# A change to a kernel

A Trainium2 kernel in Tile. Each change is traced through the code before it is run; then its result is given, and at the end why.

## The inputs

From the reference program:

~~~python
D_MODEL = 1024
BATCH = 1
SEQ = 1024
DEPTH = 1
RWKV_HEADS = 8
RWKV_HD = 64
RWKV_W = RWKV_HEADS * RWKV_HD
DECAY_LORA = 64
ICLR_LORA = 64
VRES_LORA = 32
GATE_LORA = 128
LNX_EPS = 64e-5
SB_HEADS = 8
SB_HD = 64
SB_W = SB_HEADS * SB_HD
SB_BLOCK = 128
MEM_LEN = 256
MEM_HEADS = 4
MEM_HD = 128
MEM_W = MEM_HEADS * MEM_HD
N_BRANCH = 3
BRANCH_W = 512
D_FF = 2816
CONV_W = 3
NORM_EPS = 1e-6
RWKV_SPLITS = (RWKV_W, RWKV_W, RWKV_W, DECAY_LORA, ICLR_LORA, GATE_LORA)
RWKV_COLS = sum(RWKV_SPLITS)
IN_COLS = RWKV_COLS + 3 * SB_W + MEM_W + N_BRANCH * D_MODEL
kernel_name = "hybrid_rwkv7_stickbreak_memxattn_convffn"
~~~

The reference program's inputs, by name, type and shape:

~~~text
x: float32 [1, 1024, 1024]
mem: float32 [1, 256, 1024]
norm1_g: float32 [1, 1024]
w_in: float32 [1, 1024, 6912]
shift_mu: float32 [1, 1792]
decay_w0: float32 [1, 512]
decay_w2: float32 [1, 64, 512]
iclr_a0: float32 [1, 512]
iclr_a2: float32 [1, 64, 512]
gate_g2: float32 [1, 128, 512]
k_k: float32 [1, 512]
k_a: float32 [1, 512]
r_k: float32 [1, 8, 64]
lnx_g: float32 [1, 512]
lnx_b: float32 [1, 512]
vres_v0: float32 [0, 512]
vres_v1: float32 [0, 512, 32]
vres_v2: float32 [0, 32, 512]
sb_q_norm_g: float32 [1, 64]
sb_k_norm_g: float32 [1, 64]
mem_norm_g: float32 [1, 1024]
w_mem_kv: float32 [1, 1024, 1024]
mem_q_norm_g: float32 [1, 128]
mem_k_norm_g: float32 [1, 128]
w_branch: float32 [1, 3, 512, 1024]
w_out: float32 [1, 1024, 1024]
norm2_g: float32 [1, 1024]
w_up: float32 [1, 1024, 5632]
conv_w: float32 [1, 3, 5632]
conv_b: float32 [1, 5632]
w_down: float32 [1, 2816, 1024]
~~~

## The kernel

This version passes the check below. Parts that the changes do not touch are left out, as marked.

~~~python
import itertools
import math
from contextlib import ExitStack
import numpy as np
import concourse.bass as bass
import concourse.tile as tile
from concourse import mybir
from concourse._compat import with_exitstack
F32 = mybir.dt.float32
F32R = mybir.dt.float32r
BF16 = mybir.dt.bfloat16
AF = mybir.ActivationFunctionType
ALU = mybir.AluOpType
AX = mybir.AxisListType
T = 1024
D = 1024
C = 64
NC = T // C
NG = NC // 2
FF = 2816
NF = FF // 128
MEM = 256
SBD = 64
OFF = 19.4
EXPM = math.exp(-0.5)
PCOLS = {}
_n = 0
for _name, _w in (
    ("g1", 8), ("mu", 14), ("w0", 4), ("a0", 4), ("k_k", 4), ("k_a", 4), ("r_k", 4),
    ("lnx_g", 4), ("lnx_b", 4), ("sbq", 1), ("sbk", 1), ("memg", 8), ("memq", 1),
    ("memk", 1), ("g2", 8), ("cw0", 44), ("cw1", 44), ("cw2", 44), ("cb", 44),
):
    PCOLS[_name] = (_n, _w)
    _n += _w
NPAR = _n
KON = {}
_n = 0
for _name, _w in (("ident", 128), ("blk", 128), ("ones", 128), ("mm", 128), ("ind", 2), ("sb", 128)):
    KON[_name] = (_n, _w)
    _n += _w
NKON = _n
class Trunk:
    def __init__(self, ctx, tc, I, out, dbg=None):
        self.ctx, self.tc, self.nc, self.I, self.out = ctx, tc, tc.nc, I, out
        self.dbg = dbg or {}
        self.uid = 0
    def nm(self, s):
        self.uid += 1
        return f"{s}_{self.uid}"
    def t4(self, tag="w4", dt=F32, n=1024):
        return self.pool_w.tile([128, n], dt, name=self.nm(tag), tag=tag, bufs=self.bufs_w[tag])
    def ps(self, tag="g"):
        return self.pool_ps.tile([128, 512], F32, name=self.nm(tag), tag=tag, bufs=self.bufs_p[tag])
    def small(self, tag, shape, dt=F32, bufs=2):
        return self.pool_s.tile(shape, dt, name=self.nm(tag), tag=tag, bufs=bufs)
    def par(self, name, i=0, n=1):
        o, _ = PCOLS[name]
        return self.params[:, o + i : o + i + n]
    def split_w(self, src):
        nc = self.nc
        raw = self.pool_wt.tile([128, 1024], F32, name=self.nm("wr"), tag="wr", bufs=2)
        nc.sync.dma_start(raw, src)
        hi = self.pool_wt.tile([128, 1024], F32R, name=self.nm("wh"), tag="wh", bufs=2)
        lo = self.pool_wt.tile([128, 1024], F32R, name=self.nm("wl"), tag="wl", bufs=2)
        nc.scalar.activation(hi, raw, AF.Copy)
        nc.gpsimd.tensor_tensor(lo, raw, hi.bitcast(F32), ALU.subtract)
        return hi, lo
    def mm3(self, outs, w, x, first, last):
        for pi, (a, b) in enumerate(((0, 0), (0, 1), (1, 0))):
            for h, o in enumerate(outs):
                self.nc.tensor.matmul(o, w[a], x[b][h], start=(first and pi == 0), stop=(last and pi == 2))
    def proj(self, src):
        w = self.split_w(src)
        out = [self.ps("mm"), self.ps("mm")]
        for k in range(8):
            ks = slice(k * 128, (k + 1) * 128)
            self.mm3(out, [a[:, ks] for a in w], self.xin(k), k == 0, k == 7)
        return out
    def transpose(self, out, in_):
        n = in_.shape[0]
        self.nc.tensor.transpose(out, in_, self.ident[:n, :n])
    def setup(self):
        nc, tc = self.nc, self.tc
        E = self.ctx.enter_context
        self.pool_c = E(tc.tile_pool(name="const", bufs=1))
        self.bufs_p = {"mm": 4, "g": 4}
        self.pool_ps = E(tc.tile_pool(name="psum", bufs=4, space=bass.MemoryType.PSUM))
        self.pool_d = E(tc.tile_pool(name="dram", bufs=1, space=bass.MemoryType.DRAM))
        self.pool_wt = E(tc.tile_pool(name="weights", bufs=2))
        self.pool_s = E(tc.tile_pool(name="small", bufs=2))
        self.kon = self.pool_c.tile([128, NKON], F32, name="kon")
        nc.sync.dma_start(self.kon, self.I["kon"])
        self.params = self.pool_c.tile([128, NPAR], F32, name="params")
        nc.sync.dma_start(self.params, self.I["params"])
        def kon(n):
            o, w = KON[n]
            return self.kon[:, o : o + w]
        self.ident, self.blk, self.ones = kon("ident"), kon("blk"), kon("ones")
        self.mm_mask, self.ind = kon("mm"), kon("ind")
        self.identb = self.pool_c.tile([128, 128], BF16, name="identb")
        nc.vector.tensor_copy(self.identb, self.ident)
        self.sbmask = self.pool_c.tile([128, 128], BF16, name="sbmask")
        nc.vector.tensor_scalar(self.sbmask, kon("sb"), -1e30, None, ALU.mult)
        self.half = self.pool_c.tile([128, 64], F32, name="half")
        nc.vector.memset(self.half, -0.5)
        self.offs = self.pool_c.tile([128, 2], F32, name="offs")
        nc.vector.memset(self.offs[:, 0:1], OFF)
        nc.vector.memset(self.offs[:, 1:2], -OFF)
        self.omm = self.pool_c.tile([128, 14], F32, name="omm")
        nc.vector.tensor_scalar(self.omm, self.par("mu", 0, 14), -1.0, 1.0, ALU.mult, ALU.add)
        self.omka = self.pool_c.tile([128, 4], F32, name="omka")
        nc.vector.tensor_scalar(self.omka, self.par("k_a", 0, 4), -1.0, 1.0, ALU.mult, ALU.add)
        self.scr = self.pool_d.tile([4, NG, 128, 1024], F32, name="scr")
        self.mad = self.pool_d.tile([128, 64, 64], F32, name="mad")
        self.vd = self.pool_d.tile([4, NG, 128, 128], F32, name="vd")
        self.td = self.pool_d.tile([4, NG, 64, 256], F32, name="td")
        self.yd = self.pool_d.tile([3, 4, 128, 1024], F32, name="yd")
        self.mrd = self.pool_d.tile([8, 128, 1024], F32, name="mrd")
        self.gsd = self.pool_d.tile([3, 8, 128, 1024], F32, name="gsd")
        self.x2d = self.pool_d.tile([8, 128, 1024], F32, name="x2d")
        self.khd = self.pool_d.tile([128, 1024], F32, name="khd")
        self.vmd = self.pool_d.tile([128, 1024], F32, name="vmd")
        self.ggd = self.pool_d.tile([4, 2, 128, 1024], F32, name="ggd")
    def rsqrt(self, out, ss, n, scale, eps):
        nc = self.nc
        t = self.small("rs", [128, 16])
        nc.vector.tensor_scalar(t[:, :n], ss, scale, eps, ALU.mult, ALU.add)
        nc.gpsimd.tensor_tensor(out, t[:, :n], self.half[:, :n], ALU.pow)
    def load_x(self):
        nc = self.nc
        self.xhi, self.xlo, sqs = [], [], []
        for k in range(8):
            raw = self.t4("at")
            nc.sync.dma_start(raw[:, :1024], self.I["xT"][k * 128 : (k + 1) * 128, :])
            hi = self.pool_x.tile([128, 1024], F32R, name=f"xhi{k}")
            lo = self.pool_x.tile([128, 1024], F32R, name=f"xlo{k}")
            sq = self.t4("qk")
            nc.scalar.activation(hi, raw[:, :1024], AF.Copy, scale=self.par("g1", k))
            nc.vector.scalar_tensor_tensor(lo, raw[:, :1024], self.par("g1", k), hi.bitcast(F32), ALU.mult, ALU.subtract)
            nc.scalar.activation(sq[:, :1024], raw[:, :1024], AF.Square)
            self.xhi.append(hi)
            self.xlo.append(lo)
            sqs.append(sq)
        self.xin = lambda k: [[t[k][:, h * 512 : (h + 1) * 512] for h in range(2)] for t in (self.xhi, self.xlo)]
        pst = self.ps("g")
        for j in range(8):
            for k in range(8):
                nc.tensor.matmul(pst[:, j : j + 1], sqs[k][:, j * 128 : (j + 1) * 128], self.ones[:, 0:1], start=(k == 0), stop=(k == 7))
        self.rsc = self.pool_c.tile([128, 8], F32, name="rsc")
        self.rsqrt(self.rsc, pst[:, :8], 8, 1.0 / D, 1e-6)
        self.rbc = self.pool_x.tile([128, 1024], F32, name="rbc")
        ex = self.t4("at")
        for j in range(8):
            nc.scalar.activation(ex[:, j * 128 : (j + 1) * 128], self.ones, AF.Copy, scale=self.rsc[:, j : j + 1])
        for h in range(2):
            pt = self.ps("g")
            for j in range(4):
                self.transpose(pt[:, j * 128 : (j + 1) * 128], ex[:, (h * 4 + j) * 128 : (h * 4 + j + 1) * 128])
            nc.scalar.activation(self.rbc[:, h * 512 : (h + 1) * 512], pt, AF.Copy)
    def shifted(self, ti, tag="w4"):
        nc = self.nc
        pp = self.proj(self.I["w_in"][ti])
        pr = self.t4(n=1026)
        nc.vector.memset(pr[:, 0:1], 0.0)
        for h in range(2):
            nc.vector.tensor_tensor(pr[:, 1 + h * 512 : 1 + (h + 1) * 512], pp[h], self.rbc[:, h * 512 : (h + 1) * 512], ALU.mult)
        tmp = self.t4()
        nc.scalar.activation(tmp[:, :1024], pr[:, 0:1024], AF.Copy, scale=self.par("mu", ti))
        out = self.t4(tag, n=1024)
        nc.vector.scalar_tensor_tensor(out[:, :1024], pr[:, 1:1025], self.omm[:, ti : ti + 1], tmp[:, :1024], ALU.mult, ALU.add)
        return out
    def bcast_heads(self, f, tag="w4"):
        nc = self.nc
        ex = self.t4(tag)
# ... lines 175 to 179 left out
        for h in range(2):
            pt = self.ps("g")
            for j in range(4):
                self.transpose(pt[:, j * 128 : (j + 1) * 128], ex[:, (h * 4 + j) * 128 : (h * 4 + j + 1) * 128])
            out.append(pt)
        return out
    def head_ss(self, sq):
        nc = self.nc
        pst = self.ps("g")
        for j in range(8):
            nc.tensor.matmul(pst[:, 2 * j : 2 * j + 2], sq[:, j * 128 : (j + 1) * 128], self.ind, start=True, stop=True)
        return pst[:, :16]
    def c8(self, x):
        return x.rearrange("p (c s) -> p c s", c=8)
    def spill(self, p, h, o, src):
        self.nc.sync.dma_start(
            self.scr[p, h * 4 : h * 4 + 4, :, o : o + 256].rearrange("g q c -> q g c"),
            src[:, :1024].rearrange("q (g c) -> q g c", g=4),
        )
    def rwkv_lora(self):
        nc = self.nc
        self.lora = self.t4("A", n=1024)
        nc.sync.dma_start(self.lora, self.I["lora"])
        self.seg = self.t4("A", n=1024)
        nc.sync.dma_start(self.seg, self.I["seg"])
        self.wa = self.shifted(12, tag="A")
        nc.scalar.activation(self.wa[0:64, :1024], self.wa[0:64, :1024], AF.Tanh)
        self.sg = self.shifted(13, tag="A")
        nc.scalar.activation(self.sg[:, :1024], self.sg[:, :1024], AF.Sigmoid)
    def rwkv_proj(self, p, out):
        for i in range(3):
            out.append(self.shifted((4, 0, 8)[i] + p, tag="at"))
            yield
    def rwkv_prep(self, p, krv):
        nc = self.nc
        k, r, v = krv
        lora, wa = self.lora, self.wa
        cs = slice(p * 128, (p + 1) * 128)
        halves = [slice(0, 512), slice(512, 1024)]
        a, g = self.t4("qk"), self.t4("qk")
        for hs in halves:
            pa = self.ps("g")
            nc.tensor.matmul(pa, lora[64:128, cs], wa[64:128, hs], start=True, stop=True)
            nc.scalar.activation(a[:, hs], pa, AF.Sigmoid, bias=self.par("a0", p))
        for hs in halves:
            pgh = self.ps("g")
            nc.tensor.matmul(pgh, lora[:, 512 + p * 128 : 512 + (p + 1) * 128], self.sg[:, hs], start=True, stop=True)
            nc.scalar.activation(g[:, hs], pgh, AF.Copy)
        kp = self.t4("qk")
        nc.scalar.activation(kp, a, AF.Identity, scale=self.par("k_a", p), bias=self.omka[:, p : p + 1])
        nc.vector.tensor_tensor(kp, k, kp, ALU.mult)
        yield
        su, P = self.t4("qk"), self.t4("qk", n=1025)
        for hs in halves:
            pu = self.ps("g")
            nc.tensor.matmul(pu, lora[0:64, cs], wa[0:64, hs], start=True, stop=True)
            nc.scalar.activation(su[:, hs], pu, AF.Sigmoid, bias=self.par("w0", p))
        nc.scalar.activation(P[:, :1024], k, AF.Square, scale=self.par("k_k", p))
        pst = self.head_ss(P)
        mx = self.small("rs", [128, 16])
        nc.vector.tensor_scalar(mx, pst, 1e-24, None, ALU.max)
        inv = self.small("inv", [128, 16])
        nc.gpsimd.tensor_tensor(inv, mx, self.half[:, :16], ALU.pow)
        yield
        rk = self.t4("qk")
        nc.vector.scalar_tensor_tensor(rk, r, self.par("r_k", p), kp, ALU.mult, ALU.mult)
        vt = self.t4("qk")
        for h, hs in enumerate(halves):
            pt = self.ps("g")
# ... lines 249 to 253 left out
        for hs in halves:
            pb = self.ps("g")
            nc.tensor.matmul(pb, self.blk, rk[:, hs], start=True, stop=True)
            nc.vector.tensor_tensor(bon[:, hs], pb, v[:, hs], ALU.mult)
        nc.vector.scalar_tensor_tensor(bon, bon, self.par("lnx_b", p), g, ALU.add, ALU.mult)
        nc.sync.dma_start(self.ggd[p, 1], bon)
        nc.scalar.activation(g, g, AF.Copy, scale=self.par("lnx_g", p))
        nc.sync.dma_start(self.ggd[p, 0], g)
        yield
        cc = Q = su
        nc.vector.tensor_tensor_scan(cc, self.seg, su, 0.0, ALU.mult, ALU.add)
        nc.scalar.activation(P[:, 1:1025], cc, AF.Exp, scale=-EXPM, bias=self.offs[:, 0:1])
        pc = self.pc[p]
        nc.scalar.activation(pc, cc.rearrange("p (c s) -> p c s", c=NC)[:, :, 63], AF.Exp, scale=-EXPM)
        nc.scalar.activation(Q, cc, AF.Exp, scale=EXPM, bias=self.offs[:, 1:2])
# ... lines 269 to 316 left out
    def inverse(self):
        nc = self.nc
        X = self.inst
        for s in range(1, 63):
            n = 63 - s
            tmp = self.pool_a.tile([128, 1024], F32, name=self.nm("it"), tag="it")
            tv = tmp[:, : s * n].rearrange("p (j t) -> p j t", j=s)
            nc.vector.tensor_tensor(tv, X[:, 0:s, s : s + 1].to_broadcast([128, s, n]), X[:, s : s + 1, s + 1 : 64].to_broadcast([128, s, n]), ALU.mult)
            nc.vector.tensor_tensor(X[:, 0:s, s + 1 : 64], X[:, 0:s, s + 1 : 64], tv, ALU.add)
        nc.vector.memset(X.rearrange("p s t -> p (s t)")[:, 0 : 64 * 64 : 65], 1.0)
        for p in range(4):
            for h2 in range(2):
                for cc in range(2):
                    i0 = p * 32 + h2 * 16 + cc
                    nc.sync.dma_start(self.td[p, :, :, cc * 128 + h2 * 64 : cc * 128 + h2 * 64 + 64], X[i0 : i0 + 15 : 2])
    def stage2(self):
        nc = self.nc
        self.y = [self.t4("qk") for _ in range(4)]
        ut = self.pool_a.tile([128, 8, 128], F32, name="ut", tag="it")
        U = [[ut[:, 2 * p + i] for i in range(2)] for p in range(4)]
# ... lines 337 to 339 left out
        for g in range(NG):
            Ls, VTs = [], []
            for p in range(4):
                L = self.t4("at")
                nc.sync.dma_start(L[:, :1024], self.scr[p, g])
                VT = self.t4("qk", n=512)
# ... lines 346 to 349 left out
            for cc in range(2):
                for p in range(4):
                    c = 2 * g + cc
                    L, VT = Ls[p], VTs[p]
# ... lines 354 to 356 left out
                    M = L[:, 512 + cc * 256 : 512 + (cc + 1) * 256]
# ... lines 358 to 413 left out
    def sb_v(self):
        nc = self.nc
        self.v = [self.t4("A", n=1024) for _ in range(4)]
        for jg in range(2):
            out = [self.ps("mm"), self.ps("mm"), self.ps("mm"), self.ps("mm")]
            for kt in range(4):
                hi, lo = self.split_w(self.I["w_v"][kt])
                for kk in range(2):
                    k = kt * 2 + kk
                    w = slice(kk * 512, (kk + 1) * 512)
                    for j in range(4):
                        js = slice((jg * 4 + j) * 128, (jg * 4 + j + 1) * 128)
                        for pi, (a, b) in enumerate(((self.xhi, hi), (self.xlo, hi), (self.xhi, lo))):
                            nc.tensor.matmul(out[j], a[k][:, js], b[:, w], start=(k == 0 and pi == 0), stop=(k == 7 and pi == 2))
            for j in range(4):
                jj = jg * 4 + j
                nc.scalar.activation(self.v[jj // 2][:, (jj % 2) * 512 : (jj % 2 + 1) * 512], out[j], AF.Copy, scale=self.rsc[:, jj : jj + 1])
            yield
    def head_norm(self, pst, nh, width, fold):
# ... lines 433 to 441 left out
        return f
    def sb_qk(self, p, out):
        nc = self.nc
        pp = self.proj(self.I["w_in"][18 + p])
        sq, kr = self.t4(), self.t4()
        for h in range(2):
            hs = slice(h * 512, (h + 1) * 512)
            nc.scalar.activation(sq[:, hs], pp[h], AF.Square)
            nc.scalar.activation(kr[:, hs], pp[h], AF.Copy, scale=self.par("sbk"))
        fk = self.head_norm(self.head_ss(sq), 2, SBD, 1.0)
        yield
        bc = self.bcast_heads(fk)
        khi, klo = self.t4("qk", F32R, 1024), self.t4("qk", F32R, 1024)
        for h in range(2):
            hs = slice(h * 512, (h + 1) * 512)
            nc.vector.tensor_tensor(kr[:, hs], kr[:, hs], bc[h], ALU.mult)
            nc.scalar.activation(khi[:, hs], kr[:, hs], AF.Copy)
            nc.vector.tensor_tensor(klo[:, hs], kr[:, hs], khi[:, hs].bitcast(F32), ALU.subtract)
        pp = self.proj(self.I["w_in"][14 + p])
        sq = self.t4()
        qhi, qlo = self.t4("qk", F32R, 1024), self.t4("qk", F32R, 1024)
        for h in range(2):
            hs = slice(h * 512, (h + 1) * 512)
            nc.scalar.activation(sq[:, hs], pp[h], AF.Square)
            nc.scalar.activation(qhi[:, hs], pp[h], AF.Copy, scale=self.par("sbq"))
            nc.vector.scalar_tensor_tensor(qlo[:, hs], pp[h], self.par("sbq"), qhi[:, hs].bitcast(F32), ALU.mult, ALU.subtract)
        f = self.head_norm(self.head_ss(sq), 2, SBD, SBD ** -0.5)
        nf = self.small("nf", [128, 16])
        nc.vector.tensor_scalar(nf, f, -1.0, None, ALU.mult)
        out.extend((qhi, qlo, khi, klo, f, nf))
        yield
    def sb_attn(self, p, qk):
        nc = self.nc
        qhi, qlo, khi, klo, f, nf = qk
        units = [(half, h2, half * 4 + bb) for half in range(2) for h2 in range(2) for bb in range(4)]
        st = {}
        def front(u):
            half, h2, b = units[u]
            q = slice(h2 * 64, h2 * 64 + 64)
            W = (b + 1) * 128
            ts = slice(b * 128, (b + 1) * 128)
            sn, sp = self.t4("at", n=1024), self.t4("at", n=1024)
            for w0 in range(0, W, 512):
                w1 = min(w0 + 512, W)
                pz = self.ps("g")
                last = w1 == W
                for pi, (x, z) in enumerate(((qhi, khi), (qhi, klo), (qlo, khi))):
                    nc.tensor.matmul(pz[:, : w1 - w0], x[q, ts], z[q, w0:w1], start=(pi == 0), stop=(pi == 2 and not last))
                if last:
                    nc.tensor.matmul(pz[:, w1 - w0 - 128 : w1 - w0], self.identb, self.sbmask, start=False, stop=True)
                i = 2 * b + h2
                nc.scalar.activation(sn[:, w0:w1], pz[:, : w1 - w0], AF.Sigmoid, scale=nf[:, i : i + 1])
                nc.scalar.activation(sp[:, w0:w1], pz[:, : w1 - w0], AF.Sigmoid, scale=f[:, i : i + 1])
            nc.vector.tensor_tensor_scan(sn[:, :W][:, ::-1], sn[:, :W][:, ::-1], sp[:, :W], 1.0, ALU.mult, ALU.bypass)
            nc.vector.tensor_tensor(sp[:, : W - 1], sp[:, : W - 1], sn[:, 1:W], ALU.mult)
            st[u] = (sn, sp)
        def back(u):
            half, h2, b = units[u]
            q = slice(h2 * 64, h2 * 64 + 64)
            W = (b + 1) * 128
            at, sp = st.pop(u)
            if h2 == 0 and b % 4 == 0:
                st["py"] = self.ps("mm")
            py = st["py"]
            for w0 in range(0, W, 512):
                w1 = min(w0 + 512, W)
                pt = self.ps("g")
                for o in range(w0, w1, 128):
                    self.transpose(pt[:, o - w0 : o - w0 + 128], sp[:, o : o + 128])
                nc.scalar.activation(at[:, w0:w1], pt[:, : w1 - w0], AF.Copy)
            for j in range(b + 1):
                vo = (j % 2) * 512 + p * 128 + h2 * 64
                nc.tensor.matmul(
                    py[q, (b % 4) * 128 : (b % 4 + 1) * 128], self.v[j // 2][:, vo : vo + 64], at[:, j * 128 : (j + 1) * 128],
                    start=(j == 0), stop=(j == b))
            if h2 == 1 and b % 4 == 3:
                hs = slice(half * 512, (half + 1) * 512)
                y = self.t4("ys", n=512)
                nc.scalar.activation(y, py, AF.Copy)
                nc.sync.dma_start(self.yd[1, p, :, hs], y)
                if "ys" in self.dbg:
                    nc.sync.dma_start(self.dbg["ys"][p * 128 : (p + 1) * 128, hs], y)
        SK = 2
        for u in range(len(units) + SK):
            if u < len(units):
                front(u)
            if u >= SK:
                back(u - SK)
            yield
    def mem_kv(self):
        nc = self.nc
        mhi, mlo, sqs = [], [], []
# ... lines 534 to 555 left out
        def mx(t, k, cs):
            o = (k % 4) * 256
            return t[k // 4][:, o + cs.start : o + cs.stop]
        vm = self.t4()
        pv = [self.ps("mm"), self.ps("mm")]
# ... lines 561 to 573 left out
        sq, kr = self.t4(), self.t4()
# ... lines 575 to 577 left out
            pk = self.ps("mm")[:, :256]
# ... lines 579 to 606 left out
    def mem_load(self):
        nc = self.nc
        kr, self.vm = self.t4("A"), self.t4("A")
        self.kx = [self.t4("A", F32R), self.t4("A", F32R)]
        nc.sync.dma_start(kr, self.khd)
        nc.sync.dma_start(self.vm, self.vmd)
        nc.scalar.activation(self.kx[0], kr, AF.Copy)
        nc.vector.tensor_tensor(self.kx[1], kr, self.kx[0].bitcast(F32), ALU.subtract)
    def mem_q(self, h, out):
        nc = self.nc
        pp = self.proj(self.I["w_in"][26 + h])
        sq = self.t4()
        qhi, qlo = self.t4("qk", F32R), self.t4("qk", F32R)
        for i in range(2):
            hs = slice(i * 512, (i + 1) * 512)
            nc.scalar.activation(sq[:, hs], pp[i], AF.Square)
            nc.scalar.activation(qhi[:, hs], pp[i], AF.Copy, scale=self.par("memq"))
            nc.vector.scalar_tensor_tensor(qlo[:, hs], pp[i], self.par("memq"), qhi[:, hs].bitcast(F32), ALU.mult, ALU.subtract)
        pst = self.ps("g")
        for j in range(8):
            nc.tensor.matmul(pst[:, j : j + 1], sq[:, j * 128 : (j + 1) * 128], self.ones[:, 0:1], start=True, stop=True)
        f = self.head_norm(pst, 1, 128, 128 ** -0.5)
        out.extend((qhi, qlo, f))
        yield
# ... lines 631 to 667 left out
            py = self.ps("mm")
# ... lines 669 to 677 left out
    def split_y(self, ys):
        nc = self.nc
        hi = self.pool_a.tile([128, 4, 1024], F32R, name=self.nm("yhi"), tag="inst")
# ... lines 681 to 687 left out
    def load_y(self, b):
        ys = []
        for k in range(4):
            y = self.t4("w4")
            self.nc.sync.dma_start(y, self.yd[b, k])
            ys.append(y)
        return self.split_y(ys)
    def gate(self, b, d):
        nc = self.nc
        pp = self.proj(self.I["w_in"][30 + b * 8 + d])
        g = self.t4()
        for h in range(2):
            hs = slice(h * 512, (h + 1) * 512)
            nc.vector.tensor_tensor(g[:, hs], pp[h], self.rbc[:, hs], ALU.mult)
        nc.scalar.activation(g, g, AF.Sigmoid)
        return g
    def branch_mm(self, b, d, w, y):
        out = [self.ps("mm"), self.ps("mm")]
        for k in range(4):
            ks = slice(k * 256 + (d % 2) * 128, k * 256 + (d % 2) * 128 + 128)
            self.mm3(out, [a[:, ks] for a in w], [[y[k][i][:, h * 512 : (h + 1) * 512] for h in range(2)] for i in range(2)], k == 0, k == 3)
        return out
    def gate_store(self, b, ds):
        for d in ds:
            g = self.gate(b, d)
            self.nc.sync.dma_start(self.gsd[b, d], g)
            self.stored.add((b, d))
            yield
    def gate_get(self, b, d):
        if (b, d) not in self.stored:
            return self.gate(b, d)
        g = self.t4()
        self.nc.sync.dma_start(g, self.gsd[b, d])
        return g
    def branch(self, b, first):
        nc = self.nc
        y = self.load_y(b)
        for d in range(8):
            g = self.gate_get(b, d)
            if d % 2 == 0:
                w = self.split_w(self.I["w_br"][b, d // 2])
            pp = self.branch_mm(b, d, w, y)
            for h in range(2):
                hs = slice(h * 512, (h + 1) * 512)
                nc.vector.tensor_tensor(g[:, hs], pp[h], g[:, hs], ALU.mult)
            if not first:
                o = self.t4()
                nc.sync.dma_start(o, self.mrd[d])
                nc.gpsimd.tensor_tensor(g, g, o, ALU.add)
            nc.sync.dma_start(self.mrd[d], g)
            yield
    def branch_last(self):
        nc = self.nc
        y = self.split_y(self.yT)
        self.mg = [[[self.pool_l.tile([128, 2, 512], F32R, name=f"mg{i}_{h}_{k}", tag="l4") for k in range(4)] for h in range(2)] for i in range(2)]
        for d in range(8):
# ... lines 744 to 747 left out
            nc.sync.dma_start(o, self.mrd[d])
            pp = self.branch_mm(0, d, w, y)
            for h in range(2):
                hs = slice(h * 512, (h + 1) * 512)
                nc.vector.tensor_tensor(g[:, hs], pp[h], g[:, hs], ALU.mult)
                nc.vector.tensor_tensor(g[:, hs], g[:, hs], o[:, hs], ALU.add)
                hi = self.mg[0][h][d // 2][:, d % 2]
                nc.scalar.activation(hi, g[:, hs], AF.Copy)
                nc.vector.tensor_tensor(self.mg[1][h][d // 2][:, d % 2], g[:, hs], hi.bitcast(F32), ALU.subtract)
    def r4(self, tag="r4", dt=F32, n=1024):
        return self.pool_r.tile([128, n], dt, name=self.nm(tag), tag=tag, bufs=self.bufs_r[tag])
    def out_proj(self):
        nc = self.nc
        wo = []
        for k in range(8):
            raw = self.pool_wt.tile([128, 1024], F32, name=self.nm("wr"), tag="wr", bufs=2)
            nc.sync.dma_start(raw, self.I["w_out"][k])
            hi, lo = self.r4(dt=F32R), self.r4(dt=F32R)
            nc.scalar.activation(hi, raw, AF.Copy)
            nc.gpsimd.tensor_tensor(lo, raw, hi.bitcast(F32), ALU.subtract)
            wo.append((hi, lo))
        self.h2 = [[], []]
        for half in range(2):
            for i in range(2):
                self.h2[i].append([
                    (self.pool_l if half else self.pool_h).tile([128, 2, 512], F32R, name=f"h2_{i}_{half}_{k}", tag="l4") for k in range(4)])
            for tq in range(4):
                tt = half * 4 + tq
                tl = slice(tq * 128, (tq + 1) * 128)
                pp = [self.ps("mm"), self.ps("mm")]
                for k in range(8):
                    self.mm3(pp, [self.mg[i][half][k // 2][:, k % 2, tl] for i in range(2)],
                             [[wo[k][i][:, n * 512 : (n + 1) * 512] for n in range(2)] for i in range(2)], k == 0, k == 7)
                x = self.r4("x2")
                nc.sync.dma_start(x, self.I["x"][tt * 128 : (tt + 1) * 128, :])
                for n in range(2):
                    ns = slice(n * 512, (n + 1) * 512)
                    nc.vector.tensor_tensor(x[:, ns], pp[n], x[:, ns], ALU.add)
                nc.sync.dma_start(self.x2d[tt], x)
                if "x2" in self.dbg:
                    nc.sync.dma_start(self.dbg["x2"][tt * 128 : (tt + 1) * 128, :], x)
                sq = self.r4("x2")
                ss = self.small("ss2", [128, 1])
                nc.scalar.activation(sq, x, AF.Square, accum_out=ss)
                rs = self.small("rs2", [128, 1])
                self.rsqrt(rs, ss, 1, 1.0 / D, 1e-6)
                nc.scalar.activation(sq, x, AF.Copy, scale=rs)
                for kb in range(2):
                    pt = self.ps("g")
                    for kk in range(4):
                        k = kb * 4 + kk
                        self.transpose(pt[:, kk * 128 : (kk + 1) * 128], sq[:, k * 128 : (k + 1) * 128])
                    for kk in range(4):
                        k = kb * 4 + kk
                        src = pt[:, kk * 128 : (kk + 1) * 128]
                        hi = self.h2[0][half][k // 2][:, k % 2, tl]
                        nc.scalar.activation(hi, src, AF.Copy, scale=self.par("g2", k))
                        nc.vector.scalar_tensor_tensor(self.h2[1][half][k // 2][:, k % 2, tl], src, self.par("g2", k), hi.bitcast(F32), ALU.mult, ALU.subtract)
        self.xin = lambda k: [[self.h2[i][h][k // 2][:, k % 2] for h in range(2)] for i in range(2)]
    def conv(self, ti):
        nc = self.nc
        pp = self.proj(self.I["w_up"][ti])
        u, c = self.r4("u", n=1026), self.r4("cv")
        nc.vector.memset(u[:, 0:2], 0.0)
        for h in range(2):
            hs = slice(h * 512, (h + 1) * 512)
            nc.scalar.activation(u[:, 2 + h * 512 : 2 + (h + 1) * 512], pp[h], AF.Copy)
            nc.scalar.activation(c[:, hs], pp[h], AF.Identity, scale=self.par("cw2", ti), bias=self.par("cb", ti))
        nc.vector.scalar_tensor_tensor(c, u[:, 1:1025], self.par("cw1", ti), c, ALU.mult, ALU.add)
        nc.vector.scalar_tensor_tensor(c, u[:, 0:1024], self.par("cw0", ti), c, ALU.mult, ALU.add)
        return c
    def ffn(self):
        nc = self.nc
        acc = []
        for tt in range(8):
            a = self.pool_l.tile([128, 1024], F32, name=f"acc{tt}", tag="l4")
            nc.sync.dma_start(a, self.x2d[tt])
            acc.append(a)
        G = 2
        for g in range(NF // G):
            act, wd = [], []
            for i in range(G):
                f = g * G + i
                cg = self.conv(f)
                cv = self.conv(NF + f)
                sg = self.r4("cv")
                nc.scalar.activation(sg, cg, AF.Sigmoid)
                nc.vector.tensor_tensor(cg, cg, sg, ALU.mult)
                nc.vector.tensor_tensor(cg, cg, cv, ALU.mult)
                hi, lo = self.r4("act", F32R), self.r4("act", F32R)
                nc.scalar.activation(hi, cg, AF.Copy)
                nc.vector.tensor_tensor(lo, cg, hi.bitcast(F32), ALU.subtract)
                act.append((hi, lo))
            for i in range(G):
                f = g * G + i
                raw = self.pool_wt.tile([128, 1024], F32, name=self.nm("wr"), tag="wr", bufs=2)
                nc.sync.dma_start(raw, self.I["w_down"][f])
                hi, lo = self.r4("wd", F32R), self.r4("wd", F32R)
                nc.scalar.activation(hi, raw, AF.Copy)
                nc.gpsimd.tensor_tensor(lo, raw, hi.bitcast(F32), ALU.subtract)
                wd.append((hi, lo))
            for tt in range(8):
                tl = slice(tt * 128, (tt + 1) * 128)
                pp = [self.ps("g"), self.ps("g")]
                for i in range(G):
                    self.mm3(pp, [a[:, tl] for a in act[i]], [[w[:, n * 512 : (n + 1) * 512] for n in range(2)] for w in wd[i]], i == 0, i == G - 1)
                for n in range(2):
                    ns = slice(n * 512, (n + 1) * 512)
                    nc.vector.tensor_tensor(acc[tt][:, ns], pp[n], acc[tt][:, ns], ALU.add)
                if g == NF // G - 1:
                    nc.sync.dma_start(self.out[0, tl, :], acc[tt])
    def weave(self, main, filler, ratio, off=300):
        acc = 0.0
        it = iter(main)
        while True:
            with self.tc.high_priority(offset=off):
                if next(it, self) is self:
                    return
            acc += ratio
            while acc >= 1.0:
                acc -= 1.0
                next(filler, None)
    def run(self):
        nc, tc = self.nc, self.tc
        self.setup()
        sx, sw, sl, sr = ExitStack(), ExitStack(), ExitStack(), ExitStack()
        self.pool_x = sx.enter_context(tc.tile_pool(name="xp", bufs=1))
        self.pool_a = sw.enter_context(tc.tile_pool(name="ap", bufs=1, side="right"))
        self.bufs_w = {"w4": 3, "A": 4, "qk": 8, "at": 6, "ys": 1}
        self.pc = [self.pool_a.tile([128, NC], F32, name=f"pc{p}") for p in range(4)]
        self.inst = self.pool_a.tile([128, 64, 64], F32, name="inst", tag="inst")
        self.stored = set()
        self.rsc2 = self.pool_c.tile([128, 8], F32, name="rsc2")
        drain = lambda g: [None for _ in g]
        chain = itertools.chain
        self.pool_w = sw.enter_context(tc.tile_pool(name="w1", bufs=1, side="right"))
        self.load_x()
        nc.vector.tensor_tensor(self.rsc2, self.rsc, self.rsc, ALU.mult)
        self.rwkv_lora()
        krv, qk, mq = ([[] for _ in range(4)] for _ in range(3))
        drain(self.rwkv_proj(0, krv[0]))
        for p in range(4):
            f = self.rwkv_proj(p + 1, krv[p + 1]) if p < 3 else self.sb_v()
            self.weave(self.rwkv_prep(p, krv[p]), f, 0.3)
            drain(f)
        drain(self.sb_qk(0, qk[0]))
        for p in range(4):
            f = self.sb_qk(p + 1, qk[p + 1]) if p < 3 else chain(self.mem_kv(), self.mem_q(0, mq[0]))
            self.weave(self.sb_attn(p, qk[p]), f, 0.25 if p < 3 else 0.5)
            drain(f)
        self.inverse()
        self.mem_load()
        for h in range(4):
            f = self.mem_q(h + 1, mq[h + 1]) if h < 3 else self.gate_store(1, range(0, 2))
            self.weave(self.mem_attn(h, mq[h]), f, 0.5)
            drain(f)
        f = chain(self.branch(1, True), self.branch(2, False), self.gate_store(0, range(8)))
        for _ in range(2):
            next(f)
        self.weave(self.stage2(), f, 0.2)
        with tc.high_priority(offset=300):
            self.group_norm()
        drain(f)
        sx.close()
        self.pool_l = sl.enter_context(tc.tile_pool(name="l4", bufs=16))
        self.branch_last()
        sw.close()
        self.bufs_r = {"r4": 16, "x2": 2, "u": 2, "cv": 4, "act": 6, "wd": 6}
        self.pool_h = sr.enter_context(tc.tile_pool(name="h2", bufs=8, side="right"))
        with tc.tile_pool(name="r4", bufs=16, side="right") as self.pool_r:
            self.out_proj()
        with tc.tile_pool(name="ff", bufs=2, side="right") as self.pool_r:
# ... lines 920 to 922 left out
def layout(inputs):
    f = lambda a: np.ascontiguousarray(np.asarray(a))
    g = {k: np.asarray(v) for k, v in inputs.items()}
    col = lambda a, n: a.reshape(n, 128).T
    w_in = g["w_in"][0]
    cw = g["conv_w"][0]
    par = np.concatenate([
        col(g["norm1_g"][0], 8), col(g["shift_mu"][0], 14), col(g["decay_w0"][0], 4), col(g["iclr_a0"][0], 4),
        col(g["k_k"][0], 4), col(g["k_a"][0], 4), col(g["r_k"][0].reshape(-1), 4), col(g["lnx_g"][0], 4), col(g["lnx_b"][0], 4),
        np.tile(g["sb_q_norm_g"][0], 2)[:, None], np.tile(g["sb_k_norm_g"][0], 2)[:, None], col(g["mem_norm_g"][0], 8),
        g["mem_q_norm_g"][0][:, None], g["mem_k_norm_g"][0][:, None], col(g["norm2_g"][0], 8),
        col(cw[0], 44), col(cw[1], 44), col(cw[2], 44), col(g["conv_b"][0], 44)], axis=1)
    i = np.arange(128)
    kon = np.zeros((128, NKON), np.float32)
    def put(n, a):
        o, w = KON[n]
        kon[:, o : o + w] = a
    put("ident", np.eye(128))
    put("blk", (i[:, None] // 64 == i[None, :] // 64))
    put("ones", 1.0)
    s, t = (i % 64)[:, None], (i % 64)[None, :]
    mm = np.where(i[None, :] < 64, s <= t, s < t)
    put("mm", mm)
    put("ind", (i[:, None] // 64 == np.arange(2)[None, :]))
    tiles = lambda w, n: w.reshape(8, 128, n, 128).transpose(2, 1, 0, 3).reshape(n, 128, 1024)
    put("sb", (i[:, None] <= i[None, :]))
    rows = lambda w: w.reshape(4, 2, 128, 512).transpose(0, 2, 1, 3).reshape(4, 128, 1024)
    wkv = g["w_mem_kv"][0]
    return {
        "x": f(g["x"][0]),
        "xT": f(g["x"][0].T),
        "memT": f(g["mem"][0].T.reshape(8, 128, MEM).transpose(1, 0, 2).reshape(128, 8 * MEM)),
        "params": f(par),
        "kon": kon,
        "seg": f(np.broadcast_to((np.arange(1024) % 64 > 0).astype(np.float32), (128, 1024))),
        "w_in": f(tiles(w_in, 54)),
# ... lines 959 to 967 left out
def build(nc, arrays, dbg_shapes=None):
    I = {k: nc.dram_tensor(f"in_{k}_dram", a.shape, mybir.dt.from_np(a.dtype), kind="ExternalInput").ap() for k, a in arrays.items()}
    out = nc.dram_tensor("out_0_dram", (1, T, D), F32, kind="ExternalOutput").ap()
    dbg = {k: nc.dram_tensor(f"dbg_{k}", s, F32, kind="ExternalOutput").ap() for k, s in (dbg_shapes or {}).items()}
    with tile.TileContext(nc) as tc, ExitStack() as ctx:
        Trunk(ctx, tc, I, out, dbg).run()
def kernel(**inputs):
    import concourse.bacc as bacc
    from concourse.bass_utils import run_bass_kernel_spmd
    arrays = layout(inputs)
    nc = bacc.Bacc("TRN2", target_bir_lowering=False, num_devices=1)
    build(nc, arrays)
    r = run_bass_kernel_spmd(nc, [{f"in_{k}_dram": a for k, a in arrays.items()}], core_ids=[0])
    return r.results[0]["out_0_dram"]
~~~

## The check

Each version is built for the chip and then run in the instruction-level simulator with its race detector on. The run must end, and the outputs must be finite and agree with the reference within bounds. A version can fail by a data race, a semaphore race, a deadlock, NaN or inf, wrong values, a read of memory that it has not written, or a refusal by the build. The simulator fills memory that was never written with NaN and refuses most reads of bytes that still belong to an earlier tile. Tile gives a tile its slot at its first write; tiles of one tag take their slots in the order in which the code first writes them, while other ready work may be reordered; a deadlock over slots is found when the kernel is built. The race detector takes semaphore waits and drains, with what follows from them, as order. Queue order serves between TensorE's matmuls and transposes, except in the row-tile case below; on another engine it does not order a compute instruction's write after an earlier compute instruction's read, whatever the distance. It also counts as data races, when nothing orders them, two engines on one PSUM bank and 32-partition quadrant, reads included; two matmuls from different row tiles of one tiling mode into one bank and quadrant; and two Pool instructions in which different Q7 cores both read or both write the same 16 partitions, the cores being counted from each operand's start partition. A wait on an engine's compute instruction covers its earlier compute instructions. Most reads of SBUF or PSUM bytes last written under another tensor's name are refused, padding included.

## Change 1, to the kernel above

~~~diff
--- before.py
+++ after.py
@@ -56,15 +56,19 @@
     def par(self, name, i=0, n=1):
         o, _ = PCOLS[name]
         return self.params[:, o + i : o + i + n]
+    def load_w(self, src):
+        raw = self.pool_wt.tile([128, 1024], F32, name=self.nm("wr"), tag="wr", bufs=2)
+        self.nc.sync.dma_start(raw, src)
+        return raw
+    def split_raw(self, raw, hi, lo):
+        self.nc.scalar.activation(hi, raw, AF.Copy)
+        self.nc.gpsimd.tensor_tensor(lo, raw, hi.bitcast(F32), ALU.subtract)
+        return hi, lo
     def split_w(self, src):
-        nc = self.nc
-        raw = self.pool_wt.tile([128, 1024], F32, name=self.nm("wr"), tag="wr", bufs=2)
-        nc.sync.dma_start(raw, src)
+        raw = self.load_w(src)
         hi = self.pool_wt.tile([128, 1024], F32R, name=self.nm("wh"), tag="wh", bufs=2)
         lo = self.pool_wt.tile([128, 1024], F32R, name=self.nm("wl"), tag="wl", bufs=2)
-        nc.scalar.activation(hi, raw, AF.Copy)
-        nc.gpsimd.tensor_tensor(lo, raw, hi.bitcast(F32), ALU.subtract)
-        return hi, lo
+        return self.split_raw(raw, hi, lo)
     def mm3(self, outs, w, x, first, last):
         for pi, (a, b) in enumerate(((0, 0), (0, 1), (1, 0))):
             for h, o in enumerate(outs):
@@ -89,27 +93,13 @@
         self.pool_wt = E(tc.tile_pool(name="weights", bufs=2))
         self.pool_s = E(tc.tile_pool(name="small", bufs=2))
         self.kon = self.pool_c.tile([128, NKON], F32, name="kon")
-        nc.sync.dma_start(self.kon, self.I["kon"])
         self.params = self.pool_c.tile([128, NPAR], F32, name="params")
         nc.sync.dma_start(self.params, self.I["params"])
         def kon(n):
             o, w = KON[n]
             return self.kon[:, o : o + w]
         self.ident, self.blk, self.ones = kon("ident"), kon("blk"), kon("ones")
-        self.mm_mask, self.ind = kon("mm"), kon("ind")
-        self.identb = self.pool_c.tile([128, 128], BF16, name="identb")
-        nc.vector.tensor_copy(self.identb, self.ident)
-        self.sbmask = self.pool_c.tile([128, 128], BF16, name="sbmask")
-        nc.vector.tensor_scalar(self.sbmask, kon("sb"), -1e30, None, ALU.mult)
-        self.half = self.pool_c.tile([128, 64], F32, name="half")
-        nc.vector.memset(self.half, -0.5)
-        self.offs = self.pool_c.tile([128, 2], F32, name="offs")
-        nc.vector.memset(self.offs[:, 0:1], OFF)
-        nc.vector.memset(self.offs[:, 1:2], -OFF)
-        self.omm = self.pool_c.tile([128, 14], F32, name="omm")
-        nc.vector.tensor_scalar(self.omm, self.par("mu", 0, 14), -1.0, 1.0, ALU.mult, ALU.add)
-        self.omka = self.pool_c.tile([128, 4], F32, name="omka")
-        nc.vector.tensor_scalar(self.omka, self.par("k_a", 0, 4), -1.0, 1.0, ALU.mult, ALU.add)
+        self.mm_mask, self.ind, self.sbk = kon("mm"), kon("ind"), kon("sb")
         self.scr = self.pool_d.tile([4, NG, 128, 1024], F32, name="scr")
         self.mad = self.pool_d.tile([128, 64, 64], F32, name="mad")
         self.vd = self.pool_d.tile([4, NG, 128, 128], F32, name="vd")
@@ -121,33 +111,71 @@
         self.khd = self.pool_d.tile([128, 1024], F32, name="khd")
         self.vmd = self.pool_d.tile([128, 1024], F32, name="vmd")
         self.ggd = self.pool_d.tile([4, 2, 128, 1024], F32, name="ggd")
+    def consts(self):
+        nc = self.nc
+        self.half = self.pool_c.tile([128, 16], F32, name="half")
+        nc.vector.memset(self.half, -0.5)
+        self.offs = self.pool_c.tile([128, 2], F32, name="offs")
+        nc.vector.memset(self.offs[:, 0:1], OFF)
+        nc.vector.memset(self.offs[:, 1:2], -OFF)
+        self.omm = self.pool_c.tile([128, 14], F32, name="omm")
+        nc.vector.tensor_scalar(self.omm, self.par("mu", 0, 14), -1.0, 1.0, ALU.mult, ALU.add)
+        self.omka = self.pool_c.tile([128, 4], F32, name="omka")
+        nc.vector.tensor_scalar(self.omka, self.par("k_a", 0, 4), -1.0, 1.0, ALU.mult, ALU.add)
+        self.identb = self.pool_c.tile([128, 128], BF16, name="identb")
+        nc.vector.tensor_copy(self.identb, self.ident)
+        self.sbmask = self.pool_c.tile([128, 128], BF16, name="sbmask")
+        nc.vector.tensor_scalar(self.sbmask, self.sbk, -1e30, None, ALU.mult)
     def rsqrt(self, out, ss, n, scale, eps):
         nc = self.nc
         t = self.small("rs", [128, 16])
         nc.vector.tensor_scalar(t[:, :n], ss, scale, eps, ALU.mult, ALU.add)
         nc.gpsimd.tensor_tensor(out, t[:, :n], self.half[:, :n], ALU.pow)
-    def load_x(self):
-        nc = self.nc
-        self.xhi, self.xlo, sqs = [], [], []
+    def startup(self):
+        nc = self.nc
+        self.xhi, self.xlo, sqs, ws = [], [], [], []
+        first = (12, 13, 4)
         for k in range(8):
+            if k < 6 and k % 2 == 0:
+                raww = self.load_w(self.I["w_in"][first[k // 2]])
             raw = self.t4("at")
-            nc.sync.dma_start(raw[:, :1024], self.I["xT"][k * 128 : (k + 1) * 128, :])
+            nc.sync.dma_start(raw, self.I["xT"][k * 128 : (k + 1) * 128, :])
             hi = self.pool_x.tile([128, 1024], F32R, name=f"xhi{k}")
             lo = self.pool_x.tile([128, 1024], F32R, name=f"xlo{k}")
-            sq = self.t4("qk")
-            nc.scalar.activation(hi, raw[:, :1024], AF.Copy, scale=self.par("g1", k))
-            nc.vector.scalar_tensor_tensor(lo, raw[:, :1024], self.par("g1", k), hi.bitcast(F32), ALU.mult, ALU.subtract)
-            nc.scalar.activation(sq[:, :1024], raw[:, :1024], AF.Square)
+            nc.scalar.activation(hi, raw, AF.Copy, scale=self.par("g1", k))
+            nc.vector.scalar_tensor_tensor(lo, raw, self.par("g1", k), hi.bitcast(F32), ALU.mult, ALU.subtract)
             self.xhi.append(hi)
             self.xlo.append(lo)
+            if k < 6 and k % 2 == 0:
+                if k < 4:
+                    hi = self.pool_wt.tile([128, 1024], F32R, name=self.nm("wh"), tag="wh", bufs=2)
+                    lo = self.pool_wt.tile([128, 1024], F32R, name=self.nm("wl"), tag="wl", bufs=2)
+                else:
+                    hi, lo = self.t4(dt=F32R), self.t4(dt=F32R)
+                ws.append(self.split_raw(raww, hi, lo))
+            sq = self.t4("qk")
+            nc.scalar.activation(sq, raw, AF.Square)
             sqs.append(sq)
+        nc.sync.dma_start(self.kon, self.I["kon"])
+        self.lora = self.t4("A")
+        nc.sync.dma_start(self.lora, self.I["lora"])
+        self.seg = self.t4("A")
+        nc.sync.dma_start(self.seg, self.I["seg"])
         self.xin = lambda k: [[t[k][:, h * 512 : (h + 1) * 512] for h in range(2)] for t in (self.xhi, self.xlo)]
+        pps = [[self.ps(t), self.ps(t)] for t in ("mm", "mm", "g")]
+        for k in range(8):
+            ks = slice(k * 128, (k + 1) * 128)
+            for w, pp in zip(ws, pps):
+                self.mm3(pp, [a[:, ks] for a in w], self.xin(k), k == 0, k == 7)
         pst = self.ps("g")
         for j in range(8):
             for k in range(8):
                 nc.tensor.matmul(pst[:, j : j + 1], sqs[k][:, j * 128 : (j + 1) * 128], self.ones[:, 0:1], start=(k == 0), stop=(k == 7))
+        self.consts()
         self.rsc = self.pool_c.tile([128, 8], F32, name="rsc")
         self.rsqrt(self.rsc, pst[:, :8], 8, 1.0 / D, 1e-6)
+        self.rsc2 = self.pool_c.tile([128, 8], F32, name="rsc2")
+        nc.vector.tensor_tensor(self.rsc2, self.rsc, self.rsc, ALU.mult)
         self.rbc = self.pool_x.tile([128, 1024], F32, name="rbc")
         ex = self.t4("at")
         for j in range(8):
@@ -157,9 +185,14 @@
             for j in range(4):
                 self.transpose(pt[:, j * 128 : (j + 1) * 128], ex[:, (h * 4 + j) * 128 : (h * 4 + j + 1) * 128])
             nc.scalar.activation(self.rbc[:, h * 512 : (h + 1) * 512], pt, AF.Copy)
-    def shifted(self, ti, tag="w4"):
-        nc = self.nc
-        pp = self.proj(self.I["w_in"][ti])
+        self.wa = self.shifted(12, "A", pps[0])
+        nc.scalar.activation(self.wa[0:64], self.wa[0:64], AF.Tanh)
+        self.sg = self.shifted(13, "A", pps[1])
+        nc.scalar.activation(self.sg, self.sg, AF.Sigmoid)
+        return self.shifted(4, "at", pps[2])
+    def shifted(self, ti, tag, pp=None):
+        nc = self.nc
+        pp = pp or self.proj(self.I["w_in"][ti])
         pr = self.t4(n=1026)
         nc.vector.memset(pr[:, 0:1], 0.0)
         for h in range(2):
@@ -196,18 +229,8 @@
             self.scr[p, h * 4 : h * 4 + 4, :, o : o + 256].rearrange("g q c -> q g c"),
             src[:, :1024].rearrange("q (g c) -> q g c", g=4),
         )
-    def rwkv_lora(self):
-        nc = self.nc
-        self.lora = self.t4("A", n=1024)
-        nc.sync.dma_start(self.lora, self.I["lora"])
-        self.seg = self.t4("A", n=1024)
-        nc.sync.dma_start(self.seg, self.I["seg"])
-        self.wa = self.shifted(12, tag="A")
-        nc.scalar.activation(self.wa[0:64, :1024], self.wa[0:64, :1024], AF.Tanh)
-        self.sg = self.shifted(13, tag="A")
-        nc.scalar.activation(self.sg[:, :1024], self.sg[:, :1024], AF.Sigmoid)
     def rwkv_proj(self, p, out):
-        for i in range(3):
+        for i in range(len(out), 3):
             out.append(self.shifted((4, 0, 8)[i] + p, tag="at"))
             yield
     def rwkv_prep(self, p, krv):
@@ -760,24 +783,29 @@
         nc = self.nc
         wo = []
         for k in range(8):
-            raw = self.pool_wt.tile([128, 1024], F32, name=self.nm("wr"), tag="wr", bufs=2)
-            nc.sync.dma_start(raw, self.I["w_out"][k])
-            hi, lo = self.r4(dt=F32R), self.r4(dt=F32R)
-            nc.scalar.activation(hi, raw, AF.Copy)
-            nc.gpsimd.tensor_tensor(lo, raw, hi.bitcast(F32), ALU.subtract)
-            wo.append((hi, lo))
+            wo.append(self.split_raw(self.load_w(self.I["w_out"][k]), self.r4(dt=F32R), self.r4(dt=F32R)))
         self.h2 = [[], []]
         for half in range(2):
             for i in range(2):
                 self.h2[i].append([
                     (self.pool_l if half else self.pool_h).tile([128, 2, 512], F32R, name=f"h2_{i}_{half}_{k}", tag="l4") for k in range(4)])
+            pre = []
+            if half == 0:
+                pre = [[self.ps(t), self.ps(t)] for t in ("mm", "mm", "g", "g")]
+                for k in range(8):
+                    for tq in range(4):
+                        self.mm3(pre[tq], [self.mg[i][0][k // 2][:, k % 2, tq * 128 : (tq + 1) * 128] for i in range(2)],
+                                 [[wo[k][i][:, n * 512 : (n + 1) * 512] for n in range(2)] for i in range(2)], k == 0, k == 7)
             for tq in range(4):
                 tt = half * 4 + tq
                 tl = slice(tq * 128, (tq + 1) * 128)
-                pp = [self.ps("mm"), self.ps("mm")]
-                for k in range(8):
-                    self.mm3(pp, [self.mg[i][half][k // 2][:, k % 2, tl] for i in range(2)],
-                             [[wo[k][i][:, n * 512 : (n + 1) * 512] for n in range(2)] for i in range(2)], k == 0, k == 7)
+                if pre:
+                    pp = pre[tq]
+                else:
+                    pp = [self.ps("mm"), self.ps("mm")]
+                    for k in range(8):
+                        self.mm3(pp, [self.mg[i][half][k // 2][:, k % 2, tl] for i in range(2)],
+                                 [[wo[k][i][:, n * 512 : (n + 1) * 512] for n in range(2)] for i in range(2)], k == 0, k == 7)
                 x = self.r4("x2")
                 nc.sync.dma_start(x, self.I["x"][tt * 128 : (tt + 1) * 128, :])
                 for n in range(2):
@@ -824,7 +852,7 @@
             nc.sync.dma_start(a, self.x2d[tt])
             acc.append(a)
         G = 2
-        for g in range(NF // G):
+        def up(g):
             act, wd = [], []
             for i in range(G):
                 f = g * G + i
@@ -839,13 +867,9 @@
                 nc.vector.tensor_tensor(lo, cg, hi.bitcast(F32), ALU.subtract)
                 act.append((hi, lo))
             for i in range(G):
-                f = g * G + i
-                raw = self.pool_wt.tile([128, 1024], F32, name=self.nm("wr"), tag="wr", bufs=2)
-                nc.sync.dma_start(raw, self.I["w_down"][f])
-                hi, lo = self.r4("wd", F32R), self.r4("wd", F32R)
-                nc.scalar.activation(hi, raw, AF.Copy)
-                nc.gpsimd.tensor_tensor(lo, raw, hi.bitcast(F32), ALU.subtract)
-                wd.append((hi, lo))
+                wd.append(self.split_raw(self.load_w(self.I["w_down"][g * G + i]), self.r4("wd", F32R), self.r4("wd", F32R)))
+            return act, wd
+        def down(g, act, wd):
             for tt in range(8):
                 tl = slice(tt * 128, (tt + 1) * 128)
                 pp = [self.ps("g"), self.ps("g")]
@@ -856,6 +880,11 @@
                     nc.vector.tensor_tensor(acc[tt][:, ns], pp[n], acc[tt][:, ns], ALU.add)
                 if g == NF // G - 1:
                     nc.sync.dma_start(self.out[0, tl, :], acc[tt])
+        prev = up(0)
+        for g in range(1, NF // G + 1):
+            cur = up(g) if g < NF // G else None
+            down(g - 1, *prev)
+            prev = cur
     def weave(self, main, filler, ratio, off=300):
         acc = 0.0
         it = iter(main)
@@ -877,28 +906,27 @@
         self.pc = [self.pool_a.tile([128, NC], F32, name=f"pc{p}") for p in range(4)]
         self.inst = self.pool_a.tile([128, 64, 64], F32, name="inst", tag="inst")
         self.stored = set()
-        self.rsc2 = self.pool_c.tile([128, 8], F32, name="rsc2")
         drain = lambda g: [None for _ in g]
         chain = itertools.chain
         self.pool_w = sw.enter_context(tc.tile_pool(name="w1", bufs=1, side="right"))
-        self.load_x()
-        nc.vector.tensor_tensor(self.rsc2, self.rsc, self.rsc, ALU.mult)
-        self.rwkv_lora()
         krv, qk, mq = ([[] for _ in range(4)] for _ in range(3))
+        krv[0].append(self.startup())
         drain(self.rwkv_proj(0, krv[0]))
         for p in range(4):
             f = self.rwkv_proj(p + 1, krv[p + 1]) if p < 3 else self.sb_v()
             self.weave(self.rwkv_prep(p, krv[p]), f, 0.3)
             drain(f)
         drain(self.sb_qk(0, qk[0]))
+        gates = chain(self.gate_store(1, range(8)), self.gate_store(2, range(4)))
+        take = lambda n: itertools.islice(gates, n)
         for p in range(4):
-            f = self.sb_qk(p + 1, qk[p + 1]) if p < 3 else chain(self.mem_kv(), self.mem_q(0, mq[0]))
-            self.weave(self.sb_attn(p, qk[p]), f, 0.25 if p < 3 else 0.5)
+            f = chain(self.sb_qk(p + 1, qk[p + 1]), take(2)) if p < 3 else chain(self.mem_kv(), self.mem_q(0, mq[0]), take(1))
+            self.weave(self.sb_attn(p, qk[p]), f, 0.22 if p < 3 else 0.5)
             drain(f)
         self.inverse()
         self.mem_load()
         for h in range(4):
-            f = self.mem_q(h + 1, mq[h + 1]) if h < 3 else self.gate_store(1, range(0, 2))
+            f = chain(self.mem_q(h + 1, mq[h + 1]), take(1)) if h < 3 else take(2)
             self.weave(self.mem_attn(h, mq[h]), f, 0.5)
             drain(f)
         f = chain(self.branch(1, True), self.branch(2, False), self.gate_store(0, range(8)))
~~~

### Trace

1. The diff, hunk by hunk.
   - `load_w`, `split_raw` and `split_w`: the old split is cut in two; tags `wr`, `wh`, `wl`.
   - `setup`: the `kon` load and the derived constants leave; `self.sbk` is a view.
   - `consts`: rebuilds them; `half` shrinks from 64 to 16 columns.
   - `startup`: replaces `load_x` and `rwkv_lora`. It preloads weights for tiles 12, 13 and 4, holds six PSUM tiles (four `mm`, two `g`), loads `kon`, and puts two weight halves in `w4`.
   - `shifted` takes `pp`; `rwkv_proj` starts at `len(out)`.
   - `out_proj`: for half 0, eight PSUM tiles (`mm` 4, `g` 4) are accumulated before the `tq` loop.
   - `ffn`: `up(g)` is issued before `down(g - 1)`.
   - `run`: twelve gates are spread over fillers; `rsc2` moves into `startup`.

2. The split helpers. `split_raw` issues the same ScalarE copy and Pool subtract on SBUF operands. In `out_proj` the arguments evaluate as the load, then `hi`, then `lo`, so the pairs match. Nothing changes in the bytes.

3. Is `kon` read before it is written? The views in `setup` issue no instruction. The loop in `startup` reads `raw`, `par("g1", k)` and weights; `params` is still loaded in `setup`. The first reader of `kon` is the `pst` matmul with `self.ones[:, 0:1]`, after `nc.sync.dma_start(self.kon, ...)`. `consts()` follows, then `rsqrt` reads `half`, and `shifted` reads `omm`. Writers precede readers throughout.

4. Is `half` with 16 columns enough? `rsqrt` takes `t` of `[128, 16]`, so its `n` is at most 16, and `rwkv_prep` reads `self.half[:, :16]`. `head_norm`, `group_norm` and `mem_kv` are partly left out; nothing is assumed about them.

5. Slots in `startup`. `wr` has two: the third `raww`, at k=4, takes the first's slot once its Copy and subtract have run. `wh` and `wl` hold two each, for tiles 12 and 13. `w4` holds `hi` and `lo` of tile 4 in two of three slots. In `shifted(12)`, `pr` takes the third; `tmp` waits on the matmuls of tile 4, which depend on nothing later. `qk` holds eight `sq`, exactly eight slots, freed by the `pst` matmuls. `A` holds lora, seg, wa, sg: four of four.

6. PSUM in `startup`. `mm`: four for pps[0] and pps[1]. `g`: pps[2] takes two, `pst` the third, the transpose `pt` for h=0 the fourth. The `pt` for h=1 is the fifth. pps[2] is read only by `shifted(4, ...)`, which needs `rbc`, so those two stay held. However, `pst` frees after `rsqrt` reads it, and slots come from a free pool, so h=1 can use it. This is closed by `self.rsqrt(self.rsc, pst[:, :8], ...)`. Each accumulation group of `pps` has its own bank, so interleaving the three pairs over k does not let one `start` clear another's bits, the zero region being one bank as the Trainium skill's PSUM page states.

7. `krv[0]`. `startup` returns the tile for index 4, equal to `(4, 0, 8)[0] + 0`; `rwkv_proj(0, krv[0])` then runs i=1 and 2. For p>0 the list is empty and i runs from 0. The order k, r, v holds.

8. Gates. Takes are 2, 2, 2, 1 in the attention loop and 1, 1, 1, 2 in the memory loop: 12, equal to 8 + 4. `stored.add` follows the store, and `gate_get` loads from `gsd` only what was stored. No gate is skipped.

9. `ffn`. `act` has 6 slots. `up(0)` takes 4, and `up(1)` takes 2 and needs 2 more, which `down(0)` frees. Does `down(0)` need anything from `up(1)`? It reads `act` and `wd` of group 0 and `acc`, and writes `g` tiles, while `conv` uses `mm`. `down(0)` is therefore ready work that can be scheduled while `up(1)` waits. `wd` has the same shape: 4 held, 2 more, then a wait on `down(0)`. No cycle is found there.

10. `out_proj`, half 0. `pre = [[self.ps(t), self.ps(t)] for t in ("mm", "mm", "g", "g")]`: pre[0] and pre[1] fill all four `mm`; pre[2] and pre[3] fill all four `g`, since `self.bufs_p = {"mm": 4, "g": 4}`. All are written in the k loop before any `tq` body. The question is who frees a `g` slot before the first transpose asks for one.

11. Trip tq=0. `x` (call it x_0) takes one `x2` slot; the adds read pre[0] and free two `mm`. `sq_0` takes the second `x2` slot (`"x2": 2`). Then `pt = self.ps("g")` is first written by a transpose of `sq_0`. The four `g` slots belong to pre[2] and pre[3]; the only readers of pre[2] are the adds of tq=2, those of pre[3] the adds of tq=3. So `pt` must wait for tq=2.

12. Can tq=2 run ahead? First writes in tag `x2` go x_0, sq_0, x_1, sq_1, x_2. x_0 frees after its store to `x2d`, the Square and the Copy, none of which needs `pt`; x_1 takes that slot and the adds read pre[1]. sq_1 next needs a slot. One holds sq_0, released only after all eight transposes into `pt` tiles. The other holds x_1, which the Square writing sq_1 itself reads, so it cannot be freed first. x_2 comes after sq_1 in the tag.

13. The circle: `pt` of tq=0 waits for a `g` slot; that slot waits for the adds of tq=2; those wait for x_2; x_2 waits behind sq_1; sq_1 waits for sq_0's slot; sq_0 waits for `pt`. Could the four freed `mm` slots help? `pt` asks for tag `g`, which has its own four. Tile's reordering cannot help, because every arc is a slot or data dependence or the order of first writes in a tag.

14. Weighing. The startup reordering and the `ffn` pipeline show no fault in printed lines. The `out_proj` circle does not depend on schedule, and a slot deadlock is found when the kernel is built, before any run. The forecast is a deadlock at the first `pt` in `out_proj`, half 0. The left-out parts could matter only through an earlier refusal, for which the printed lines give no sign.

Verdict before the run: it deadlocks (chance of passing: 3 in 100).

### Result

The version deadlocked.

~~~text
DeadlockException: Deadlock detected!
Tile wr_1735_10747 (needed by I-10748, InstDMACopy from kernel.py::61) is waiting for a slot of tag 'wr' of pool 'weights' (bufs=2); all of that tag's slots are held by wr_1718_10609, wr_1725_10674.
Tile wh_1719_10611 (needed by I-10613, InstActivation from kernel.py::64) is waiting for a slot of tag 'wh' of pool 'weights' (bufs=2); all of that tag's slots are held by wh_1702_10473, wh_1709_10538.
Tile g_1642_9944 (needed by I-9945, InstMatmult from kernel.py::85) is waiting for a slot of tag 'g' of pool 'psum' (bufs=4); all of that tag's slots are held by g_1633_9735, g_1634_9736, g_1635_9737, g_1636_9738.
Tile x2_1645_9975 (needed by I-9977, InstActivation from kernel.py::819) is waiting for a slot of tag 'x2' of pool 'r4' (bufs=2); all of that tag's slots are held by x2_1638_9936, x2_1644_9970.
Tile mm_1683_10273 (needed by I-10275, InstMatmult from kernel.py::75) is waiting for a slot of tag 'mm' of pool 'psum' (bufs=4); all of that tag's slots are held by mm_1665_10095, mm_1666_10096, mm_1674_10184, mm_1675_10185.
If the tiles on a line above must be live at the same time, raise bufs= for their tag or give some of them another tag.
  line 1007, in kernel: build(nc, arrays)
  line 1000, in build: with tile.TileContext(nc) as tc, ExitStack() as ctx:
~~~

## Trying a fix

Step 13 found this circle: g_1642 is the first `pt`, g_1633 to g_1636 are pre[2] and pre[3], and x2_1645 is sq_1, behind x2_1638 and x2_1644. A repair must leave `g` slots for `pt`; preloading three trips does so within the existing pools.

~~~diff
--- before.py
+++ after.py
@@ -792,7 +792,7 @@
             pre = []
             if half == 0:
-                pre = [[self.ps(t), self.ps(t)] for t in ("mm", "mm", "g", "g")]
+                pre = [[self.ps(t), self.ps(t)] for t in ("mm", "mm", "g")]
                 for k in range(8):
-                    for tq in range(4):
+                    for tq in range(len(pre)):
                         self.mm3(pre[tq], [self.mg[i][0][k // 2][:, k % 2, tq * 128 : (tq + 1) * 128] for i in range(2)],
                                  [[wo[k][i][:, n * 512 : (n + 1) * 512] for n in range(2)] for i in range(2)], k == 0, k == 7)
@@ -800,5 +800,5 @@
                 tt = half * 4 + tq
                 tl = slice(tq * 128, (tq + 1) * 128)
-                if pre:
+                if tq < len(pre):
                     pp = pre[tq]
                 else:
~~~

Three pairs hold four `mm` and two `g` slots, so both `pt` tiles of trip 0 find slots and `sq_0` is released. Trip 3 takes the `mm` pair that the adds of trip 0 free. No space is added. The risk is a fault hidden behind this one: `ffn` with `up(1)` ahead of `down(0)`, or wrong values from earlier parts, but `down(0)` needs nothing that `up(1)` holds. Chance of passing: 88 in 100.

The patched version passed the check.

The run confirms that the patch cures the fault for the check; the patched version was not run on a chip. It gives up the preload of the fourth pair: trip 3 accumulates inside the loop, once trip 0's adds free `mm` slots. The try's "must leave `g` slots for `pt`" is too strong: by the order of first writes, a third `x2` slot would let sq_1 and then x_2 be written while sq_0 waits, and the adds of trip 2 would free two `g` slots. That repair was not run. No run tested the `startup`, gate and `ffn` hunks alone.

## Why change 1 failed

The deciding rule, from the check's text, is that tiles of one tag are first written in code order; the slot counts come from the code. That order keeps the `x` of tq=2 behind the `sq` of tq=1, so the adds that free `g` cannot run ahead. In the earlier passing kernel `pp` came only from `mm`, so all four `g` slots were left for `pt`.

On a chip. The build stops while the instructions are being ordered, so no program exists and nothing reaches a chip.

The trace in hindsight. The forecast was right, and steps 10 to 13 decided it. Step 4 left `half` at 16 columns open because `head_norm` and `mem_kv` are printed only in part and `group_norm` not at all. The patched version passes with that width and with the `startup`, gate and `ffn` changes in place, so those doubts are settled for the check. The trace named no second fault, and the run showed none.

To carry over. When a change accumulates into several tiles ahead of a loop and takes some from a tag that the loop body also allocates, count the slots left at the first trip. Then check whether the trip that frees them can run before it, given the order of first writes in every other tag it needs.
